# A change to a kernel

A Trainium2 kernel in Tile. Each change is traced through the code before it is run; then its result is given, and at the end why.

## The inputs

From the reference program:

~~~python
D_MODEL = 1024
BATCH = 1
SEQ = 1024
DEPTH = 1
RET_HEADS = 4
RET_QK_DIM = 128
RET_V_DIM = 256
RET_CHUNK = 128
RET_QK_W = RET_HEADS * RET_QK_DIM
RET_V_W = RET_HEADS * RET_V_DIM
NA_HEADS = 8
NA_HEAD_DIM = 64
NA_W = NA_HEADS * NA_HEAD_DIM
GRID_W = 64
NA_WIN_ROWS = 8
NA_WIN_COLS = 16
NA_Q_BLOCK_COLS = 16
NA_K_BLOCK_COLS = 32
NA_REL_ROWS = 2 * NA_WIN_ROWS - 1
NA_REL_COLS = 2 * NA_WIN_COLS - 1
D_FF = 2816
RMS_EPS = 1e-6
ROPE_BASE = 10000.0
NEG_INF = -1e30
MIX_SPLITS = (RET_QK_W, RET_QK_W, RET_V_W, RET_V_W, NA_W, NA_W, NA_W, D_MODEL, D_MODEL)
MIX_IN_W = sum(MIX_SPLITS)
kernel_name = "hybrid_retention_natten_macaron_block"
_drawn_inputs = setup_inputs
def setup_inputs(seed: int = 0) -> dict:
    key = jax.random.key(seed)
    ks = jax.random.split(key, 20)
    f32 = jnp.float32
    def w(k, shape, fan_in):
        return jax.random.normal(k, (DEPTH,) + shape, f32) * (fan_in ** -0.5)
    def gain(k):
        return 1.0 + 0.05 * jax.random.normal(k, (DEPTH, D_MODEL), f32)
    gamma0 = 1.0 - 2.0 ** (-5.0 - np.arange(RET_HEADS, dtype=np.float32))
    logit0 = jnp.asarray(np.log(gamma0 / (1.0 - gamma0)), f32)
    return {
        "x": jax.random.normal(ks[0], (BATCH, SEQ, D_MODEL), f32),
        "ffn1_pre_norm": gain(ks[1]),
        "ffn1_w_in": w(ks[2], (D_MODEL, 2 * D_FF), D_MODEL),
        "ffn1_w_out": w(ks[3], (D_FF, D_MODEL), D_FF),
        "ffn1_post_norm": gain(ks[4]),
        "mix_pre_norm": gain(ks[5]),
        "w_mix_in": w(ks[6], (D_MODEL, MIX_IN_W), D_MODEL),
        "ret_decay_fwd": logit0[None] + 0.1 * jax.random.normal(ks[7], (DEPTH, RET_HEADS), f32),
        "ret_decay_bwd": logit0[None] + 0.1 * jax.random.normal(ks[8], (DEPTH, RET_HEADS), f32),
        "na_rel_bias": 0.02 * jax.random.normal(ks[9], (DEPTH, NA_HEADS, NA_REL_ROWS, NA_REL_COLS), f32),
        "w_ret_out": w(ks[10], (RET_V_W, D_MODEL), RET_V_W),
        "w_na_out": w(ks[11], (NA_W, D_MODEL), NA_W),
        "w_mix_out": w(ks[12], (D_MODEL, D_MODEL), D_MODEL),
        "mix_post_norm": gain(ks[13]),
        "ffn2_pre_norm": gain(ks[14]),
        "ffn2_w_in": w(ks[15], (D_MODEL, 2 * D_FF), D_MODEL),
        "ffn2_w_out": w(ks[16], (D_FF, D_MODEL), D_FF),
        "ffn2_post_norm": gain(ks[17]),
    }
def setup_inputs(seed=0):
    import zlib
    import numpy as np
    out = dict(_drawn_inputs(seed))
    spreads = {}
    factors = {'na_rel_bias': 8.0, 'ffn2_post_norm': 3.635}
    for name, (base, spread) in spreads.items():
        noise = np.random.default_rng([zlib.crc32(name.encode()), seed]).standard_normal(out[name].shape)
        drawn = base * np.exp(spread * noise) if base else spread * noise
        out[name] = __import__('jax').numpy.asarray(drawn.astype(out[name].dtype))
    for name, factor in factors.items():
        out[name] = (out[name] * factor).astype(out[name].dtype)
    return out
~~~

## The kernel

This version passes the check below. Parts that the changes do not touch are left out, as marked.

~~~python
from contextlib import ExitStack
import numpy as np
import concourse.bass as bass
import concourse.tile as tile
from concourse import mybir
from concourse.masks import make_identity
from concourse._compat import with_exitstack
F32 = mybir.dt.float32
F32R = mybir.dt.float32r
AF = mybir.ActivationFunctionType
ALU = mybir.AluOpType
AX = mybir.AxisListType
PSUM = bass.MemoryType.PSUM
DRAM = bass.MemoryType.DRAM
P = 128
D = 1024
S = 1024
KT = D // P
TT = S // P
DFF = 2816
FT = DFF // P
EPS = 1e-6
RH = 4
NHP = 4
NA_FILL = (12, 2, 2)
RET_FILL = (14, 2, 2, 4, 2, 3, 0, 1, 2)
FLIP_FILL = (8, 8, 8, 8, 2)
LOADS = (0, 2, 4, 6, 9, 12, 14, 17, 20, 23, 26, 29)
NA_UNITS = ((0, 0, 0), (3, 1, 0), (1, 0, 1), (1, 0, 2), (4, 1, 1), (4, 1, 2), (2, 0, 3), (5, 1, 3))
KEY_OFF = (0, 8, 24, 32)
RET_SCALE = 128 ** -0.5
class Core:
    def __init__(self, tc, const, wpool, psum, dram):
        self.tc, self.nc = tc, tc.nc
        self.const, self.wpool, self.psum, self.dram = const, wpool, psum, dram
        nc = self.nc
        self.ident = const.tile([P, P], F32, name="ident")
        make_identity(nc, self.ident)
        self.mhalf = const.tile([P, 8], F32, name="mhalf")
        nc.gpsimd.memset(self.mhalf, -0.5)
        self.small = None
    def split(self, h, l, src, scale=None, eng=None):
        nc = self.nc
        hf = h.bitcast(F32)
        if scale is None:
            nc.scalar.copy(h, src)
            (eng or nc.vector).tensor_tensor(l, src, hf, ALU.subtract)
        else:
            nc.scalar.activation(h, src, AF.Copy, scale=scale)
            nc.vector.scalar_tensor_tensor(l, src, scale, hf, op0=ALU.mult, op1=ALU.subtract)
    def store(self, dst, src):
        self.nc.gpsimd.dma_start(dst, src)
    def raw(self, src, n=D):
        raw = self.wpool.tile([P, D], F32, tag="wraw", name="wraw", bufs=3)
        self.nc.sync.dma_start(raw[:, :n], src)
        return raw
    def piece(self, src, eng=None):
        h = self.wpool.tile([P, 512], F32R, tag="wh", name="wh", bufs=8)
        l = self.wpool.tile([P, 512], F32R, tag="wl", name="wl", bufs=8)
        self.split(h, l, src, eng=eng)
        return h, l
    def load_w(self, src):
        raw = self.raw(src)
        return [self.piece(raw[:, b * 512:(b + 1) * 512]) for b in range(2)]
    def mm3(self, ps, a, b, start, stop):
        mm = self.nc.tensor.matmul
        mm(ps, a[0], b[0], start=start, stop=False)
        mm(ps, a[0], b[1], start=False, stop=False)
        mm(ps, a[1], b[0], start=False, stop=stop)
    def bank(self, tag="ps", bufs=6):
        return self.psum.tile([P, 512], F32, tag=tag, name=tag, bufs=bufs)
    def rstd(self, ms, n):
        r = self.small.tile([P, 8], F32, tag="rstd", name="rstd", bufs=4)
        self.nc.gpsimd.tensor_tensor(r[:, :n], ms, self.mhalf[:, :n], ALU.pow)
        return r
    def norm_T(self, x, gain, t, pool, put, ss=None):
        nc = self.nc
        xn = pool.tile([P, D], F32, tag="tmp", name="tmp", bufs=3)
        if ss is None:
            ss = self.small.tile([P, 3], F32, tag="ss3", name="ss3", bufs=6)
            for b in range(2):
                bs = slice(b * 512, (b + 1) * 512)
                nc.scalar.activation(xn[:, bs], x[:, bs], AF.Square, scale=1.0 / 32.0, accum_out=ss[:, b:b + 1])
        with self.tc.high_priority(offset=100):
            nc.vector.tensor_scalar(ss[:, 2:3], ss[:, 0:1], ss[:, 1:2], EPS, ALU.add, ALU.add)
            r = self.rstd(ss[:, 2:3], 1)
        for b in range(2):
            bs = slice(b * 512, (b + 1) * 512)
            nc.vector.scalar_tensor_tensor(xn[:, bs], x[:, bs], r[:, 0:1], gain[:, bs], op0=ALU.mult, op1=ALU.mult)
        return lambda: self.flip([xn[:, :512], xn[:, 512:]], t, put)
    def flip(self, halves, t, put, tag="pt", bufs=2):
        for g, h in enumerate(halves):
            pt = self.bank(tag, bufs)
            for j in range(4):
                self.nc.tensor.transpose(pt[:, j * P:(j + 1) * P], h[:, j * P:(j + 1) * P], self.ident)
            f = put(t, g, pt.rearrange("p (k t) -> p k t", k=4))
        return f
    def proj_T(self, w, xop, nk, bank, h):
        for k in range(nk):
            ks = slice((k % 4) * P, (k % 4 + 1) * P)
            self.mm3(bank, [p[:, ks] for p in w[k // 4]], xop(k, h), k == 0, k == nk - 1)
    def out_proj(self, nk, lhs, wload, done, groups=((0, 1, 2), (3, 4, 5), (6, 7)), tail=3, lag=8, space=3):
        left = []
        def one(t, k, a, w):
            for e in [e for e in left if e[0] <= 0]:
                left.remove(e)
                f = e[1]()
                if f is not None:
                    left.append([2, f])
            for b in range(2):
                self.mm3(banks[t][b], a[t], w[b], k == 0, k == nk - 1)
            for e in left:
                e[0] -= 1
# ... lines 114 to 128 left out
class Filler:
    def __init__(self, gen):
        self.gen, self.marks = gen, set()
    def step(self):
        m = next(self.gen, "end")
        if m == "end":
            return False
        if m is not None:
            self.marks.add(m)
        return True
    def __call__(self, n):
        for _ in range(n):
            if not self.step():
                return
    def until(self, mark):
        while mark not in self.marks:
            assert self.step()
    def drain(self):
        while self.step():
            pass
class Ep:
    def __init__(self, c, pool, post, pre, half, resid, dst, put):
        self.c, self.pool, self.half, self.resid, self.dst, self.put = c, pool, half, resid, dst, put
        nc = c.nc
        self.post = pool.tile([P, D], F32, tag="gpost", name="gpost", bufs=1)
        nc.sync.dma_start(self.post, post)
        self.pre = None
        if pre is not None:
            self.pre = pool.tile([P, D], F32, tag="gpre", name="gpre", bufs=1)
            nc.sync.dma_start(self.pre, pre)
    def __call__(self, t, banks):
        c, nc = self.c, self.c.nc
        y = self.pool.tile([P, D], F32, tag="tmp", name="tmp", bufs=3)
        x = self.pool.tile([P, D], F32, tag="epx", name="epx", bufs=2)
        nc.sync.dma_start(x, self.resid(t))
        ss = c.small.tile([P, 3], F32, tag="ss3", name="ss3", bufs=6)
# ... lines 165 to 170 left out
        sx = c.small.tile([P, 3], F32, tag="ss3", name="ss3", bufs=6)
# ... lines 172 to 181 left out
class Winograd:
    NAMES = ("a11", "a12", "a22", "s1", "s2", "s3", "s4")
    def __init__(self, c, pools, tmp, bufs, spill=None):
        self.c, self.tmp, self.spill, self.s3_on_pool = c, tmp, spill, ()
        self.pools, self.bufs, self.ops = dict(zip(self.NAMES, (pools[i] for i in (0, 0, 1, 2, 2, 2, 2)))), bufs, {}
    def op(self, n):
        if n not in self.ops:
            self.ops[n] = [self.pools[n].tile([P, 4, 512], F32R, tag="x", name=f"{n}{q}",
                                              bufs=self.bufs[self.NAMES.index(n)]) for q in "hl"]
        return self.ops[n]
    def part(self, n, ts):
        return [q[:, :, ts] for q in self.op(n)]
    def put(self, t, g, pt):
# ... lines 195 to 199 left out
        def tmp():
            return self.tmp.tile([P, 4, P], F32, tag="cmb", name="cmb", bufs=4)
# ... lines 202 to 212 left out
        a21, s3 = self.a21, self.s3
        s1 = a21 if self.spill is None else tmp()
        c.split(*self.part("a22", ts), pt)
        nc.vector.tensor_tensor(s1, pt, a21, ALU.add)
        c.split(*self.part("s3", ts), s3)
        nc.vector.tensor_tensor(s3, pt, s3, ALU.subtract)
        c.split(*self.part("s1", ts), s1)
        c.split(*self.part("s2", ts), s3)
        nc.gpsimd.tensor_tensor(s3, h2, s3, ALU.subtract)
        nc.gpsimd.tensor_tensor(s3, s3, l2, ALU.add)
        return lambda: c.split(*self.part("s4", ts), s3, eng=nc.gpsimd)
def xslice(xop):
    def f(k, h):
        s = slice(h * 512, (h + 1) * 512)
        return xop[0][k // 4][:, k % 4, s], xop[1][k // 4][:, k % 4, s]
    return f
class Pairs:
    def __init__(self, c, x, srcs, held, saved=0):
        self.c, self.x, self.srcs, self.held, self.saved = c, x, srcs, held, saved
        self.begun = {}
        self.last = None
    def product(self, a, b, eng=None):
        bank = self.c.bank()
        ah, al = self.x.op(a)
        b = self.c.piece(b, eng)
        for k in range(4):
            self.c.mm3(bank, [p[:, k * P:(k + 1) * P] for p in b], (ah[:, k], al[:, k]), k == 0, k == 3)
        return bank
    def leads(self):
        for i in range(self.held):
            g = self.c.raw(self.srcs[i][0])
            self.begun[i] = []
            for j, a in enumerate(("a11", "a12")):
                self.begun[i].append(self.c.bank())
                b = self.c.piece(g[:, j * 512:(j + 1) * 512])
                ah, al = self.x.op(a)
                for k in range(4):
                    self.c.mm3(self.begun[i][j], [p[:, k * P:(k + 1) * P] for p in b], (ah[:, k], al[:, k]),
                               k == 0, k == 3)
                    yield
    def lead(self, save=None, between=(), on_pool=()):
        n = self.held + self.saved
        for i in (*range(self.held, n), *range(self.held)):
            if i in self.begun:
                continue
            g = self.c.raw(self.srcs[i][0])
            eng = self.c.nc.gpsimd if i in on_pool else None
            ps = [self.product("a11", g[:, :512], eng), self.product("a12", g[:, 512:], eng)]
            if between:
                f = between.pop(0)()
                if f is not None:
                    between.append(f)
            if i >= self.held:
                sb = [save(), save()]
                for a, b in zip(sb, ps):
                    for p, s in self.pieces(a):
                        self.c.nc.scalar.copy(p, b[:, s])
                ps = sb
            self.begun[i] = ps
    @staticmethod
    def pieces(a):
        a = a if isinstance(a, list) else [a]
        n = 512 // len(a)
        return [(p, slice(j * n, (j + 1) * n)) for j, p in enumerate(a)]
    def behind(self, e):
        if self.last is not None:
            self.c.tc.add_manual_dep(e.ins, self.last.name, mybir.DependencyInfo(
                mybir.DependencyClass.NoSync, mybir.DependencyReason.DATA), reason="order")
    def run(self, i, out, done):
        c, nc = self.c, self.c.nc
        tt = nc.vector.tensor_tensor
        g, u = (c.raw(a) for a in self.srcs[i])
        b11, b21, b12, b22 = g[:, :512], g[:, 512:], u[:, :512], u[:, 512:]
        t1, t3, t4 = b11, b12, b21
        t2 = c.wpool.tile([P, 512], F32, tag="t2", name="t2", bufs=1)
        p1 = self.begun[i][0] if i in self.begun else self.product("a11", b11)
        c11 = out(0)
        for p, s in self.pieces(p1):
            nc.scalar.copy(c11[:, s], p)
        self.behind(tt(t1, b12, b11, ALU.subtract))
        tt(t2, b22, t1, ALU.subtract)
        p6 = self.product("s2", t2)
        c12 = out(2)
        tt(c12, p6, c11, ALU.add)
        p2 = self.begun[i][1] if i in self.begun else self.product("a12", b21)
        for p, s in self.pieces(p2):
            tt(c11[:, s], p, c11[:, s], ALU.add)
        done(0)
        self.behind(tt(t3, b22, b12, ALU.subtract))
        p7 = self.product("s3", t3)
        c21 = out(1)
        self.last = tt(c21, p7, c12, ALU.add).ins
        p5 = self.product("s1", t1)
        c22 = out(3)
        tt(c22, p5, c21, ALU.add)
        tt(c12, p5, c12, ALU.add)
        done(3)
        tt(t4, b21, t2, ALU.subtract)
        p4 = self.product("a22", t4)
        tt(c21, p4, c21, ALU.add)
        done(1)
        p3 = self.product("s4", b22)
        tt(c12, p3, c12, ALU.add)
        done(2)
def ffn_in(c, pairs, pool, put):
    nc = c.nc
    for i in range(FT):
        gate = [pool.tile([P, 512], F32, tag=f"c{j}", name=f"c{j}", bufs=2) for j in range(2)]
        gt = pool.tile([P, S], F32, tag="gt", name="gt", bufs=3)
        up = gt[:, :512], gt[:, 512:]
        def done(j):
            if j < 2:
                nc.scalar.activation(gate[j], gate[j], AF.Silu)
            if j in (1, 2):
                nc.vector.tensor_tensor(up[j % 2], gate[j % 2], up[j % 2], ALU.mult)
        pairs.run(i, (*gate, *up).__getitem__, done)
        put(i, gt)
class LeftFactors:
    order = [j + h * FT // 2 for j in range(FT // 2) for h in range(2)]
    def __init__(self, c, tmp, dst):
        self.c, self.tmp, self.dst = c, tmp, dst
    def __call__(self, i, gt):
        c, eng, j = self.c, self.c.nc.gpsimd, i // 2
# ... lines 336 to 338 left out
        a11, a21, a12, a22 = self.a11, self.a21, gt[:, 512:], gt[:, :512]
        s = [self.tmp.tile([P, 4, P], F32, tag="cmb", name="cmb", bufs=4).rearrange("p k t -> p (k t)")
# ... lines 341 to 346 left out
class Blocks:
    def __init__(self, c, pools, raws):
        self.c, self.pools, self.raws, self.n = c, pools, raws, 0
    def __call__(self, src):
        p = self.pools[self.n % len(self.pools)]
        self.n += 1
        r = p.tile([P, 512], F32, tag="graw", name="graw", bufs=self.raws[p is not self.pools[0]])
        self.c.nc.sync.dma_start(r, src)
        a = [p.tile([P, 512], F32R, tag=g, name=g, bufs=self.pools.count(p)) for g in ("gh", "gl")]
        self.c.split(*a, r)
        return a
class Epilogue:
    def __init__(self, c, pool, post, pre, resid, dst, put):
        self.c, self.resid, self.dst, self.put = c, resid, dst, put
        self.src = post, pre
        self.post, self.pre = (None if g is None else pool.tile([P, D], F32, name=f"gain{i}")
                               for i, g in enumerate(self.src))
        ss = [c.small.tile([P, 6], F32, tag="ss4", name="ss4", bufs=TT) for _ in range(TT)]
        self.ss = [(s[:, :3], s[:, 3:]) for s in ss]
    def gains(self):
        for g, src in zip((self.post, self.pre), self.src):
            if g is not None:
                self.c.nc.sync.dma_start(g, src)
    def square(self, t, b, h, junk, out=None, eng=None):
        c = self.c
        c.nc.scalar.activation(junk, h, AF.Square, scale=1.0 / 16.0, accum_out=self.ss[t][0][:, b:b + 1])
        (eng or c.nc.gpsimd).tensor_tensor(h if out is None else out, h, self.post[:, b * 512:(b + 1) * 512], ALU.mult)
    def steps(self, t, x, halves):
        c, nc = self.c, self.c.nc
        ss, sx = self.ss[t]
# ... lines 377 to 394 left out
def ffn_out(c, tiles, q, blocks, w_out, gl, ep, side={}):
    nc = c.nc
    NK = FT // 2
    tt, add = nc.vector.tensor_tensor, nc.gpsimd.tensor_tensor
    spare = [t[2][:, 3] for b in tiles for t in b]
    later, rest, flips, xs = [], [], [], {}
    def quad(k, i, j):
        return tiles[i][j][k // 4][:, k % 4]
    def load(i, j, n):
        m = min(4, NK - 4 * n)
        nc.sync.dma_start(tiles[i][j][n][:, :m], w_out[2 * i + j][:, n * 2048:n * 2048 + m * 512]
                          .rearrange("p (k f) -> p k f", k=m))
    def xload(t):
        if t < 4 or ep.pre is None:
            tile = (tiles[0][1] + tiles[0][0])[t // 2]
            xs[t] = tile[:, t % 2 * 2:t % 2 * 2 + 2].rearrange("p k f -> p (k f)")
            nc.sync.dma_start(xs[t], ep.resid(t))
        else:
            xs[t] = c.raw(ep.resid(t))
    order = []
    def sub(out, a, b):
        e = nc.gpsimd.tensor_tensor(out, a, b, ALU.subtract).ins
        if order:
            c.tc.add_manual_dep(e, order[-1].name, mybir.DependencyInfo(
                mybir.DependencyClass.NoSync, mybir.DependencyReason.DATA), reason="order")
        order.append(e)
    def t1(k):
        sub(quad(k, 0, 0), quad(k, 0, 1), quad(k, 0, 0))
    def t2(k):
        sub(spare[k % 4], quad(k, 1, 1), quad(k, 0, 0))
    def t3(k):
        sub(quad(k, 0, 1), quad(k, 1, 1), quad(k, 0, 1))
    def t4(k):
        t2(k)
        sub(quad(k, 0, 0), quad(k, 1, 0), spare[k % 4])
    def p1(u, b):
        nc.scalar.copy(q[0][:, u], b)
    def p6(u, b):
        tt(q[1][:, u], b, q[0][:, u], ALU.add)
    def p5(u, b):
        nc.scalar.copy(q[2][:, u], b)
    def p7(u, b):
        tt(q[3][:, u], b, q[1][:, u], ALU.add)
        def more():
            xload(u)
            add(q[1][:, u], q[1][:, u], q[2][:, u], ALU.add)
            add(q[2][:, u], q[3][:, u], q[2][:, u], ALU.add)
            ep.square(u, 1, q[2][:, u], spare[u])
        later.extend((more, None))
    def p4(u, b):
        tt(q[3][:, u], b, q[3][:, u], ALU.add)
        ep.square(u, 0, q[3][:, u], b)
        later.extend(stages(u, (q[3][:, u], q[2][:, u])))
    def stages(t, halves):
        g = ep.steps(t, xs[t], halves)
        f = []
        return [lambda: next(g), lambda: next(g)] + [
            lambda: f.append(next(g)), lambda: f[0](*(("ps", 6) if i < 6 else ("pt", 2)))] * (ep.pre is not None)
    def p2(u, b):
        tt(q[0][:, u], b, q[0][:, u], ALU.add)
        ep.square(4 + u, 0, q[0][:, u], b)
# ... lines 456 to 471 left out
    def b11(k):
        if k < 4:
            if k % 2 == 0:
                raws.append(c.raw(w_out[0][:, k * 512:(k + 2) * 512]))
            return raws[-1][:, k % 2 * 512:k % 2 * 512 + 512]
        return quad(k, 0, 0)
# ... lines 478 to 487 left out
    def prepare(n):
        for f, n0 in zip((t1, t2, t3, t4), (8, 19, 24, 30)):
            if 0 <= n - n0 < NK:
                f(n - n0)
    def operand(n):
        if n < len(steps) and n not in operands:
            i, k = steps[n]
            operands[n] = blocks(gl[products[i][0]][:, k * 512:(k + 1) * 512]), c.piece(products[i][1](k))
    def one(u, k, a, b):
        c.mm3(banks[u], [p[:, u * P:(u + 1) * P] for p in a], b, k == 0, k == NK - 1)
# ... lines 498 to 529 left out
def stream(c, pool, src):
    def lhs(k, toks):
        n = len(toks) * P
        p0 = toks[0] * P
        raw = pool.tile([P, 384], F32, tag="graw", name="graw", bufs=2)
        h = pool.tile([P, 384], F32R, tag="gh", name="gh", bufs=3)
        l = pool.tile([P, 384], F32R, tag="gl", name="gl", bufs=3)
        c.nc.sync.dma_start(raw[:, :n], src(k)[:, p0:p0 + n])
        c.split(h[:, :n], l[:, :n], raw[:, :n])
        return {t: (h[:, j * P:(j + 1) * P], l[:, j * P:(j + 1) * P]) for j, t in enumerate(toks)}
    return lhs
def na_cores(c, pool, d, bias, fill, n0, n1, n2, side={}):
    nc = c.nc
    kop, qraw, qop, vop, ots, bts = {}, {}, {}, {}, {}, {}
    def qload(hp):
        qraw[hp] = [pool.tile([P, S], F32, tag="qraw", name="qraw", bufs=2) for _ in range(2)]
        for e in range(2):
            for half in range(2):
                nc.sync.dma_start(qraw[hp][e][64 * half:64 * half + 64], d["nq"][hp][64 * e:64 * e + 64])
    def qsplit(hp, cb):
        qop[hp, cb] = []
        for e in range(2):
            q = [pool.tile([P, 16, 16], F32R, tag=f"q{e}{p}", name=f"q{p}", bufs=2) for p in "hl"]
            c.split(*q, qraw[hp][e].rearrange("p (r c) -> p r c", c=64)[:, :, 16 * cb:16 * cb + 16], scale=0.125)
            qop[hp, cb].append([p.rearrange("p r c -> p (r c)") for p in q])
    def load(hp):
        kr = pool.tile([P, S], F32, tag="kraw", name="kraw", bufs=1)
        nc.sync.dma_start(kr, d["nk"][hp])
        kop[hp] = [pool.tile([P, S], F32R, tag=f"k{e}", name=f"k{e}", bufs=2) for e in range(2)]
        for e in range(2):
            es, es_ = slice(64 * e, 64 * e + 64), slice(64 - 64 * e, 128 - 64 * e)
            for b in range(2):
                bs = slice(b * 512, b * 512 + 512)
                c.split(kop[hp][e][es, bs], kop[hp][e][es_, bs], kr[es, bs], eng=nc.gpsimd if hp and b else None)
    def vload(hp, cb):
        vr = pool.tile([P, 4, P], F32, tag="vraw", name="vraw", bufs=1)
        vh = pool.tile([P, 4, P], F32R, tag="vh", name="vh", bufs=2)
        vl = pool.tile([P, 4, P], F32R, tag="vl", name="vl", bufs=2)
        nc.sync.dma_start(vr, d["nvg"][cb][:, :, hp * P:(hp + 1) * P].rearrange("t p d -> p t d"))
        c.split(vh, vl, vr)
        vop[hp, cb] = vh, vl
    def scores(hp, var, rg, cb):
        if (hp, var) not in bts:
            bts[hp, var] = pool.tile([P, 2, 384], F32, tag="bt", name="bt", bufs=2)
            nc.sync.dma_start(bts[hp, var], bias[hp, var])
        bt = bts[hp, var]
        s = pool.tile([P, 2, 384], F32, tag="s", name="s", bufs=2)
        st = c.small.tile([P, 6], F32, tag="nast", name="nast", bufs=4)
# ... lines 578 to 589 left out
        rc = c.small.tile([P, 2], F32, tag="ss", name="ss", bufs=4)
# ... lines 591 to 594 left out
    def flip(s):
        pth = pool.tile([P, 6, P], F32R, tag="pth", name="pth", bufs=2)
        ptl = pool.tile([P, 6, P], F32R, tag="ptl", name="ptl", bufs=2)
        for g in range(2):
            pt = c.bank("pt", 2)
            for j in range(3):
                i = 3 * g + j
                nc.tensor.transpose(pt[:, j * P:(j + 1) * P], s[:, i % 2, (i // 2) * P:(i // 2 + 1) * P], c.ident)
            c.split(pth[:, 3 * g:3 * g + 3], ptl[:, 3 * g:3 * g + 3],
                    pt[:, :384].rearrange("p (k t) -> p k t", k=3))
        return pth, ptl
    def values(hp, rg, cb, pt):
        if hp not in ots:
            ots[hp] = pool.tile([P, 16, 64], F32, tag="ot", name="ot", bufs=2)
# ... lines 609 to 620 left out
    s, pt = {}, {}
# ... lines 622 to 651 left out
class Decays:
    def __init__(self, c, pool, logits, tabs):
        nc = c.nc
        t = pool.tile([P, 8, 6], F32, name="dect")
        x = pool.tile([P, 8], F32, name="decx")
        nc.sync.dma_start(x, logits)
        a, e, z, w, s, lg = (t[:, :, i] for i in range(6))
        nc.vector.tensor_scalar(a, x, -1.0, None, ALU.mult)
        nc.vector.tensor_tensor(a, a, x, ALU.min)
        nc.scalar.activation(e, a, AF.Exp)
        nc.vector.tensor_scalar(w, e, 2.0, None, ALU.add)
        nc.vector.reciprocal(w, w)
        nc.vector.tensor_tensor(z, e, w, ALU.mult)
        nc.vector.tensor_tensor(w, z, z, ALU.mult)
        nc.vector.memset(s, 1.0 / 17.0)
        for n in (15, 13, 11, 9, 7, 5, 3, 1):
            nc.vector.tensor_tensor(s, s, w, ALU.mult)
            nc.vector.tensor_scalar(s, s, 1.0 / n, None, ALU.add)
        nc.vector.tensor_tensor(s, s, z, ALU.mult)
        nc.vector.tensor_scalar(lg, x, 0.0, None, ALU.min)
        nc.vector.scalar_tensor_tensor(lg, s, -2.0, lg, op0=ALU.mult, op1=ALU.add)
        self.lg = lg
        tb = pool.tile([P, 4], F32, name="dectb")
        nc.sync.dma_start(tb, tabs[:, 256:260])
        df = pool.tile([P, 2, P], F32, name="decd")
        nc.sync.dma_start(df.rearrange("p a b -> p (a b)"), tabs[:, :256])
        self.qd = pool.tile([P, 2, RH], F32, name="decq")
        self.kd = pool.tile([P, 2, RH], F32, name="deck")
        self.gc = pool.tile([P, 2, RH], F32, name="decg")
        self.dm = pool.tile([P, RH, P], F32, name="decm")
        for b in range(2):
            ls = lg[:, 4 * b:4 * b + 4]
            nc.vector.tensor_scalar(self.qd[:, b], ls, tb[:, b:b + 1], None, ALU.mult)
            nc.vector.tensor_scalar(self.kd[:, b], ls, tb[:, 2 + b:3 + b], None, ALU.mult)
            nc.vector.tensor_scalar(self.gc[:, b], ls, 128.0, None, ALU.mult)
        for h in range(RH):
            nc.vector.tensor_scalar(self.dm[:, h], df[:, 0], lg[:, h:h + 1], None, ALU.mult)
            nc.vector.scalar_tensor_tensor(self.dm[:, h], df[:, 1], lg[:, 4 + h:5 + h], self.dm[:, h],
                                           op0=ALU.mult, op1=ALU.add)
        for q in (self.qd, self.kd, self.gc, self.dm):
            nc.scalar.activation(q, q, AF.Exp)
        for q in (self.kd, self.dm):
            nc.vector.tensor_scalar(q, q, RET_SCALE, None, ALU.mult)
def rotate(eng, t, x, cos, sin):
    eng.tensor_tensor(t[0:64], x[64:128], sin[64:128], ALU.mult)
    eng.tensor_tensor(t[64:128], x[0:64], sin[0:64], ALU.mult)
    eng.tensor_tensor(x, x, cos, ALU.mult)
    eng.tensor_tensor(x, x, t, ALU.add)
def ret_cores(c, pool, spool, d, dec, fill, n):
    nc = c.nc
    NC = TT
    def load(h):
        raw = {}
        for q in "kq":
            raw[q] = pool.tile([P, S], F32, tag=f"{q}raw", name=f"{q}raw", bufs=1)
            nc.sync.dma_start(raw[q], d[f"r{q}"][h])
        return raw
    def split_qk(raw):
        ops = {q: [pool.tile([P, S], F32R, tag=f"{q}{p}", name=f"{q}{p}", bufs=1) for p in "hl"] for q in "kq"}
        for b in range(2):
            bs = slice(b * 512, (b + 1) * 512)
            for q in "kq":
                c.split(*[o[:, bs] for o in ops[q]], raw[q][:, bs])
        return ops
    def vchunks(h):
        vraw = {}
        def get(cc):
            if cc not in vraw:
                c0 = cc // 2 * 2
                vr = pool.tile([P, 2, 256], F32, tag="vraw", name="vraw", bufs=3)
                nc.sync.dma_start(vr, d["rv"][c0:c0 + 2, :, h * 256:(h + 1) * 256].rearrange("c p d -> p c d"))
                vraw[c0], vraw[c0 + 1] = vr[:, 0], vr[:, 1]
            v = [pool.tile([P, 256], F32R, tag=f"v{q}", name=f"v{q}", bufs=3) for q in "hl"]
            c.split(*v, vraw.pop(cc))
            return v
        return get
    def kdec(h, b, k):
        kd = [pool.tile([P, NC, P], F32R, tag=f"kd{q}", name=f"kd{q}", bufs=1) for q in "hl"]
        def half(g):
            pt = c.bank("pt", 2)
            for j in range(4):
                nc.tensor.transpose(pt[:, j * P:(j + 1) * P], k[:, (4 * g + j) * P:(4 * g + j + 1) * P], c.ident)
            c.split(*[q[:, 4 * g:4 * g + 4] for q in kd], pt.rearrange("p (k t) -> p k t", k=4),
                    scale=dec.kd[:, b, h:h + 1])
        return kd, half
    def update(h, b, kd, cc, v, old, new):
        up = c.bank()[:, :256]
        c.mm3(up, [q[:, cc] for q in kd], v, True, True)
        if old is None:
            nc.scalar.copy(new, up)
        else:
            nc.vector.scalar_tensor_tensor(new, old, dec.gc[:, b, h:h + 1], up, op0=ALU.mult, op1=ALU.add)
    def state(st, b):
        s = [pool.tile([P, 256], F32R, tag=f"s{b}{q}", name=f"s{b}{q}", bufs=2) for q in "hl"]
        c.split(*s, st)
        return s
    def scores(h, ops, cc):
        cs = slice(cc * P, (cc + 1) * P)
        sc = c.bank()[:, :P]
        c.mm3(sc, [o[:, cs] for o in ops["k"]], [o[:, cs] for o in ops["q"]], True, True)
        a = pool.tile([P, P], F32, tag="a", name="a", bufs=2)
        ap = [pool.tile([P, P], F32R, tag=f"a{q}", name=f"a{q}", bufs=2) for q in "hl"]
        nc.vector.tensor_tensor(a, sc, dec.dm[:, h], ALU.mult)
        c.split(*ap, a)
        return ap
    def norm(h, cc, cross, inner):
        y = pool.tile([P, 256], F32, tag="y", name="y", bufs=2)
        yn = pool.tile([P, 256], F32, tag="yn", name="yn", bufs=3)
# ... lines 760 to 766 left out
        ss = c.small.tile([P, 2], F32, tag="ss", name="ss", bufs=4)
        nc.scalar.activation(yn, y, AF.Square, scale=1.0 / 16.0, accum_out=ss[:, 0:1])
        nc.vector.tensor_scalar(ss[:, 1:2], ss[:, 0:1], EPS, None, ALU.add)
        r = c.rstd(ss[:, 1:2], 1)
        nc.scalar.activation(yn, y, AF.Copy, scale=r[:, 0:1])
        return yn
    def store(h, cc, yn):
        cs = slice(cc * P, (cc + 1) * P)
        rg = spool.tile([P, 2, P], F32, tag="rg", name="rg", bufs=2)
        nc.sync.dma_start(rg, d["rg"][2 * h:2 * h + 2, :, cs].rearrange("k p t -> p k t"))
        pt = c.bank("pt", 2)
        for j in range(2):
            nc.tensor.transpose(pt[:, j * P:(j + 1) * P], yn[:, j * P:(j + 1) * P], c.ident)
        nc.vector.tensor_tensor(rg, pt[:, :256].rearrange("p (k t) -> p k t", k=2), rg, ALU.mult)
        c.store(d["ry"][2 * h:2 * h + 2, :, cs].rearrange("k p t -> p k t"), rg)
    left = []
    raw = load(0)
# ... lines 784 to 786 left out
    for h in range(RH):
        fill(n[1])
        half(0)
        sb = pool.tile([P, NC, 256], F32, tag="sb", name="sb", bufs=1)
# ... lines 791 to 801 left out
        raw = load(h + 1) if h + 1 < RH else None
# ... lines 803 to 807 left out
        for cc in range(NC):
# ... lines 809 to 815 left out
            if cc < NC - 1:
                old, st = st, pool.tile([P, 256], F32, tag="st", name="st", bufs=2)
# ... lines 818 to 823 left out
            if cc > 0:
                c.mm3(cross[:, :256], q, sf, True, True)
            left.append((h, cc, norm(h, cc, cross, inner)))
            if cc < NC - 1:
                v = vget(cc + 1)
# ... lines 829 to 838 left out
@with_exitstack
def trunk_layer(ctx: ExitStack, tc, x, g1a, w1i, w1o, g1b, gma, wmt, wnv, wrv, logits, dtab, rope, bias,
                wro, wno, wmo, gmb, g2a, w2i, w2o, g2b, out):
    nc = tc.nc
    const = ctx.enter_context(tc.tile_pool(name="const", bufs=1))
    wpool = ctx.enter_context(tc.tile_pool(name="w", bufs=1))
    psum = ctx.enter_context(tc.tile_pool(name="psum", bufs=1, space=PSUM))
    dram = ctx.enter_context(tc.tile_pool(name="dram", bufs=1, space=DRAM))
    edge = ctx.enter_context(tc.tile_pool(name="edge", bufs=1, side="right"))
    c = Core(tc, const, wpool, psum, dram)
    c.small = const
    edge.tile([P, 120], F32, name="edge")
    const.tile([P, 8], F32, name="pad")
    def dt(name, shape):
        return dram.tile(shape, F32, name=name)
    gl = [{n: dt(f"g{i}{n}", [P, FT // 2 * 512]) for n in Winograd.NAMES} for i in range(2)]
    x1, x2 = dt("x1", [S, D]), dt("x2", [S, D])
    d = {
        "a21": dt("a21", [P, 4, 512]),
        "nq": dt("nq", [NHP, P, S]), "nk": dt("nk", [NHP, P, S]), "nv": dt("nv", [16, 64, 512]), "nvg": dt("nvg", [4, 4, P, 512]),
        "no": dt("no", [NHP, P, S]), "rq": dt("rq", [RH, P, S]), "rk": dt("rk", [RH, P, S]),
        "rv": dt("rv", [TT, P, D]), "rg": dt("rg", [8, P, S]), "ry": dt("ry", [8, P, S]),
        "sr": dt("sr", [8, P, S]), "sn": dt("sn", [8, P, S]), "z": dt("z", [8, P, S]), "m": dt("m", [8, P, S]),
    }
    def rows(a):
        return lambda t: a[t * P:(t + 1) * P, :]
    right, left = ExitStack(), ExitStack()
    def pool(stack, name, side="left"):
        return stack.enter_context(tc.tile_pool(name=name, bufs=1, side=side))
    apool = pool(right, "a1", "right")
    early = pool(right, "early", "right")
    wx = Winograd(c, (apool,) * 3, early, (14,) * 7)
    with tc.tile_pool(name="norm1", bufs=1) as ep:
        g = ep.tile([P, D], F32, tag="gpre", name="gpre", bufs=1)
        nc.sync.dma_start(g, g1a)
        for t in range(TT):
            xt = ep.tile([P, D], F32, tag="epx", name="epx", bufs=3)
            nc.sync.dma_start(xt, x[t * P:(t + 1) * P, :])
            f = c.norm_T(xt, g, t, ep, wx.put)()
            if f is not None:
                f()
        fin = Pairs(c, wx, [(w1i[i], w1i[FT + i]) for i in LeftFactors.order], 3, 3)
        fin.lead(lambda: early.tile([P, 512], F32, tag="lead", name="lead", bufs=6), on_pool=(3, 4, 5, 0))
    g0 = pool(left, "gl10")
    with tc.tile_pool(name="fin1", bufs=1) as fp:
        ffn_in(c, fin, fp, LeftFactors(c, early, gl[0]))
    right.close()
    spool = pool(left, "s1")
    x0pool = pool(right, "x0", "right")
    x1_stack = ExitStack()
    x1pool = pool(x1_stack, "x1", "right")
    wx = Winograd(c, (x0pool, x1pool, spool), None, (4, 4, 2, 8, 8, 8, 8), d["a21"])
    ep_stack, g_stack = ExitStack(), ExitStack()
    ep = pool(ep_stack, "ep1")
    g1 = pool(g_stack, "gl11")
    b11, b12, b21, b22 = ([p.tile([P, 4, 512], F32, tag="x", name="x", bufs=n) for p, n in q] for q in (
        ((x0pool, 4),) * 3, ((x1pool, 2), (x1pool, 2), (x0pool, 4)), ((spool, 8),) * 3, ((spool, 8),) * 3))
    q = [p.tile([P, 4, 512], F32, tag="x", name="q", bufs=n) for p, n in ((ep, 2), (ep, 2), (spool, 8), (spool, 8))]
# ... lines 897 to 901 left out
    wx.tmp = pool(g_stack, "cmb1")
    a21 = []
    def xh(t, k):
        return a21 if (t, k) == (1, 0) else wx.op(("a11", "a12", None, "a22")[2 * t + k])
    def vproj(src, groups, done):
        for toks in groups:
            banks = {t: c.bank() for t in toks}
            for k in range(KT):
                if k % 2 == 0:
                    w = ahead.pop(k // 2) if k // 2 in ahead else c.load_w(src[k // 2])
                for t in toks:
                    tt = slice((t % 4) * P, (t % 4 + 1) * P)
                    c.mm3(banks[t], [q[:, k % 4, tt] for q in xh(t // 4, k // 4)], w[k % 2], k == 0, k == KT - 1)
                    yield
            for t in toks:
                done(t, banks[t])
    evpool = []
    def ev():
        return evpool[0].tile([P, S], F32, tag="ev", name="ev", bufs=3)
    def done_nv(t, b):
        e = evpool[0].tile([P, 512], F32, tag="ev", name="ev", bufs=6 if len(evpool) == 1 else 4)
        nc.scalar.copy(e, b)
        c.store(d["nv"][2 * t:2 * t + 2].rearrange("r c d -> (r c) d"), e)
    def done_rv(j):
        def f(t, b):
            e = ev()
            nc.scalar.copy(e[:, :512], b)
            c.store(d["rv"][t][:, j * 512:(j + 1) * 512], e[:, :512])
        return f
# ... lines 931 to 936 left out
    def first():
        yield from vproj(wnv, ((0, 1, 2, 3),), done_nv)
        yield from mx.leads()
# ... lines 940 to 949 left out
    with tc.tile_pool(name="pa", bufs=1) as pa:
# ... lines 951 to 953 left out
        def half():
            return pa.tile([P, 512], F32, tag="ev", name="ev", bufs=6)
        tabs = [[pa.tile([P, 512], F32, tag="tab", name="tab", bufs=4) for _ in range(2)] for _ in range(2)]
# ... lines 957 to 959 left out
        for i, (_, _, f, g, fn) in enumerate(jobs):
            parts = {}
            def part(j):
                parts[j] = half()
                return parts[j]
            def done(j):
                h = j % 2
                if fn == "rotary":
                    rotate(turners[j], half(), parts[j], *tabs[h])
                elif fn is not None:
                    nc.scalar.activation(parts[j], parts[j], fn)
                c.store((f, g)[j // 2][:, h * 512:(h + 1) * 512], parts[j])
            mx.run(i, part, done)
            if i == 2:
                x1pool = pool(x1_stack, "x1b", "right")
                a21[:] = [x1pool.tile([P, 4, 512], F32R, name=f"a21{q}") for q in "hl"]
# ... lines 976 to 987 left out
    mix.tile([P, 40], F32, name="pad")
# ... lines 989 to 1000 left out
        hs = slice(halves[0] * 512, halves[-1] * 512 + 512)
        c.store(dst[:, hs], e[:, hs])
    def products():
# ... lines 1004 to 1014 left out
        oop = [opool.tile([P, 4, S], F32R, name=f"o{q}") for q in "hl"]
# ... lines 1016 to 1034 left out
    with tc.tile_pool(name="na", bufs=1) as na:
# ... lines 1036 to 1038 left out
    with tc.tile_pool(name="ret", bufs=1) as ret:
# ... lines 1040 to 1042 left out
    yop = [[ypool.tile([P, 4, S], F32R, tag="xy", name="xy", bufs=4) for _ in range(2)] for _ in range(2)]
# ... lines 1044 to 1051 left out
        raw = c.raw(d["ry"][k])
        c.split(yop[0][k // 4][:, k % 4], yop[1][k // 4][:, k % 4], raw)
    for i0 in (0, 3, 6):
        tiles = range(i0, min(i0 + 3, 8))
        m, z, w, banks = {}, {}, {}, {}
        for i in tiles:
            w[i] = wr.pop(i) if i in wr else c.load_w(wro[i])
            banks[i] = [c.bank() for _ in range(2)]
            for q, name, src in ((m, "m", "sr"), (z, "z", "z")):
                q[i] = ro.tile([P, S], F32, tag=name, name=name, bufs=4)
                nc.sync.dma_start(q[i], d[src][i])
        def one(i, k):
            ks = slice((k % 4) * P, (k % 4 + 1) * P)
            for h in range(2):
                c.mm3(banks[i][h], [p[:, ks] for p in w[i][k // 4]], xslice(yop)(k, h), k == 0, k == KT - 1)
# ... lines 1067 to 1080 left out
    apool = pool(a_stack, "a2", "right")
    cmb = pool(left, "cmb2")
    wx = Winograd(c, (apool,) * 3, cmb, (14,) * 7)
    wx.s3_on_pool = (4, 5)
    with tc.tile_pool(name="ep2", bufs=1) as ep:
        rest = c.out_proj(KT, stream(c, gs, lambda k: d["m"][k]), lambda k: c.load_w(wmo[k]),
                          Ep(c, ep, gmb, g2a, False, rows(x1), rows(x2), wx.put))
        fin = Pairs(c, wx, [(w2i[i], w2i[FT + i]) for i in LeftFactors.order], 3, 1)
        def save():
            return [gs.tile([P, 384], F32, tag=n, name=n, bufs=3)[:, :256] for n in ("gh", "gl")]
# ... lines 1091 to 1093 left out
    with tc.tile_pool(name="fin2", bufs=1) as fp:
# ... lines 1095 to 1099 left out
    tiles = [[[w2.tile([P, 4, 512], F32, tag="x", name="x", bufs=12) for _ in range(3)] for _ in range(2)]
             for _ in range(2)]
    with tc.tile_pool(name="out2", bufs=1) as op:
        q = [op.tile([P, 4, 512], F32, tag="q", name="q", bufs=4) for _ in range(4)]
# ... lines 1104 to 1106 left out
def _consts():
    f = np.float32
    i = np.arange(P)
    dtab = np.zeros((P, 260), f)
    dtab[:, :P] = np.maximum(i[None, :] - i[:, None], 0)
    dtab[:, P:256] = np.maximum(i[:, None] - i[None, :], 0)
    dtab[:, 256], dtab[:, 257], dtab[:, 258], dtab[:, 259] = i + 1, P - i, P - 1 - i, i
    inv = (f(1.0) / (f(10000.0) ** np.linspace(0.0, 1.0, 64, dtype=f))).astype(f)
    ang = (np.arange(S, dtype=f)[:, None] * inv[None, :]).astype(f).T
    cos, sin = np.cos(ang).astype(f), np.sin(ang).astype(f)
    rope = np.stack([np.concatenate([cos, cos]), np.concatenate([sin, -sin])], axis=1)
    return dtab, np.ascontiguousarray(rope)
def _bias_tiles(rel):
# ... lines 1120 to 1131 left out
    return out
def _tiles_T(w, k):
    return np.ascontiguousarray(w.reshape(k, P, -1, P).transpose(2, 1, 0, 3).reshape(-1, P, k * P))
def _quads(w):
    k, f = w.shape
    return np.ascontiguousarray(w.reshape(2, k // 256, P, 2, f // 2).transpose(0, 3, 2, 1, 4).reshape(4, P, -1))
def kernel(**inputs):
    import concourse.bacc as _bacc
    from concourse.bass_utils import run_bass_kernel_spmd as _run
    a = {n: np.asarray(v)[0] for n, v in inputs.items()}
    def gain(n):
        return np.ascontiguousarray(np.broadcast_to(a[n][None], (P, D)))
    wm = a["w_mix_in"]
    wt = np.concatenate([wm[:, 0:1024], wm[:, 2048:4096], wm[:, 4608:6656]], axis=1)
    dtab, rope = _consts()
    logits = np.concatenate([a["ret_decay_fwd"], a["ret_decay_bwd"]])
    wno = _tiles_T(a["w_na_out"], 4).reshape(4, 2, P, 512).transpose(0, 2, 1, 3).reshape(4, P, D)
    arrays = [
        a["x"], gain("ffn1_pre_norm"), _tiles_T(a["ffn1_w_in"], KT), _quads(a["ffn1_w_out"]),
        gain("ffn1_post_norm"), gain("mix_pre_norm"), _tiles_T(wt, KT),
        wm[:, 4096:4608].reshape(4, 2, P, 512).transpose(0, 2, 1, 3).reshape(4, P, D),
        wm[:, 1024:2048].reshape(4, 2, P, 2, 512).transpose(3, 0, 2, 1, 4).reshape(2, 4, P, D), np.broadcast_to(logits[None], (P, 8)), dtab, rope,
        _bias_tiles(a["na_rel_bias"]), _tiles_T(a["w_ret_out"], KT), wno, a["w_mix_out"].reshape(KT, P, D),
        gain("mix_post_norm"), gain("ffn2_pre_norm"), _tiles_T(a["ffn2_w_in"], KT),
        _quads(a["ffn2_w_out"]), gain("ffn2_post_norm"),
    ]
    nc = _bacc.Bacc("TRN2", target_bir_lowering=False, num_devices=1)
    feeds, args = {}, []
    for i, v in enumerate(arrays):
        v = np.ascontiguousarray(v)
        feeds[f"in_{i}_dram"] = v
        args.append(nc.dram_tensor(f"in_{i}_dram", v.shape, mybir.dt.from_np(v.dtype), kind="ExternalInput").ap())
    args.append(nc.dram_tensor("out_0_dram", (S, D), F32, kind="ExternalOutput").ap())
# ... lines 1165 to 1169 left out
~~~

## The check

Each version is built for the chip and then run in the instruction-level simulator with its race detector on. The run must end, and the outputs must be finite and agree with the reference within bounds. A version can fail by a data race, a semaphore race, a deadlock, NaN or inf, wrong values, a read of memory that it has not written, or a refusal by the build. The simulator fills memory that was never written with NaN and refuses most reads of bytes that still belong to an earlier tile. Tile gives a tile its slot at its first write; tiles of one tag take their slots in the order in which the code first writes them, while other ready work may be reordered; a deadlock over slots is found when the kernel is built.

## Change 1, to the kernel above

~~~diff
--- before.py
+++ after.py
@@ -62,11 +62,11 @@
     def load_w(self, src):
         raw = self.raw(src)
         return [self.piece(raw[:, b * 512:(b + 1) * 512]) for b in range(2)]
-    def mm3(self, ps, a, b, start, stop):
+    def mm3(self, ps, a, b, start, stop, more=False):
         mm = self.nc.tensor.matmul
-        mm(ps, a[0], b[0], start=start, stop=False)
-        mm(ps, a[0], b[1], start=False, stop=False)
-        mm(ps, a[1], b[0], start=False, stop=stop)
+        mm(ps, a[0], b[0], start=start, stop=False, skip_group_check=more)
+        mm(ps, a[0], b[1], start=False, stop=False, skip_group_check=more)
+        mm(ps, a[1], b[0], start=False, stop=stop, skip_group_check=more)
     def bank(self, tag="ps", bufs=6):
         return self.psum.tile([P, 512], F32, tag=tag, name=tag, bufs=bufs)
     def rstd(self, ms, n):
@@ -227,17 +227,26 @@
         return xop[0][k // 4][:, k % 4, s], xop[1][k // 4][:, k % 4, s]
     return f
 class Pairs:
-    def __init__(self, c, x, srcs, held, saved=0):
-        self.c, self.x, self.srcs, self.held, self.saved = c, x, srcs, held, saved
+    def __init__(self, c, x, srcs, held, saved=0, roots=None):
+        self.c, self.x, self.srcs, self.held, self.saved, self.roots = c, x, srcs, held, saved, roots
         self.begun = {}
         self.last = None
-    def product(self, a, b, eng=None):
-        bank = self.c.bank()
+    def product(self, a, b, eng=None, bank=None, start=True):
+        bank = self.c.bank() if bank is None else bank
         ah, al = self.x.op(a)
         b = self.c.piece(b, eng)
         for k in range(4):
-            self.c.mm3(bank, [p[:, k * P:(k + 1) * P] for p in b], (ah[:, k], al[:, k]), k == 0, k == 3)
+            self.c.mm3(bank, [p[:, k * P:(k + 1) * P] for p in b], (ah[:, k], al[:, k]),
+                       start and k == 0, k == 3, not start)
         return bank
+    def chain(self, i, tile, bank, eng=None, between=None):
+        g = self.c.raw(self.srcs[i][0])
+        self.product("a11", g[:, :512], eng, bank)
+        self.c.nc.scalar.copy(tile, bank)
+        if between is not None:
+            between()
+        self.product("a12", g[:, 512:], eng, bank, start=False)
+        self.begun[i] = tile, bank
     def leads(self):
         for i in range(self.held):
             g = self.c.raw(self.srcs[i][0])
@@ -285,18 +294,28 @@
         b11, b21, b12, b22 = g[:, :512], g[:, 512:], u[:, :512], u[:, 512:]
         t1, t3, t4 = b11, b12, b21
         t2 = c.wpool.tile([P, 512], F32, tag="t2", name="t2", bufs=1)
+        roots = self.roots
         p1 = self.begun[i][0] if i in self.begun else self.product("a11", b11)
         c11 = out(0)
         for p, s in self.pieces(p1):
-            nc.scalar.copy(c11[:, s], p)
+            if roots is None:
+                nc.scalar.copy(c11[:, s], p)
+            else:
+                tt(c11[:, s], p, roots[:, s], ALU.mult)
         self.behind(tt(t1, b12, b11, ALU.subtract))
         tt(t2, b22, t1, ALU.subtract)
         p6 = self.product("s2", t2)
         c12 = out(2)
         tt(c12, p6, c11, ALU.add)
-        p2 = self.begun[i][1] if i in self.begun else self.product("a12", b21)
+        if i in self.begun:
+            p2 = self.begun[i][1]
+        else:
+            p2 = self.product("a12", b21, bank=None if roots is None else p1, start=roots is None)
         for p, s in self.pieces(p2):
-            tt(c11[:, s], p, c11[:, s], ALU.add)
+            if roots is None:
+                tt(c11[:, s], p, c11[:, s], ALU.add)
+            else:
+                tt(c11[:, s], p, roots[:, s], ALU.mult)
         done(0)
         self.behind(tt(t3, b22, b12, ALU.subtract))
         p7 = self.product("s3", t3)
@@ -836,8 +855,86 @@
     for e in left:
         fill(n[8])
         store(*e)
+def first_factors(c, pool, apool, wx, fin, x, xt, gain, roots, leads):
+    nc = c.nc
+    tt, stt = nc.vector.tensor_tensor, nc.vector.scalar_tensor_tensor
+    g = pool.tile([P, KT], F32, name="gcol")
+    nc.sync.dma_start(g, gain)
+    ones = pool.tile([P, P], F32, name="ones")
+    nc.gpsimd.memset(ones, 1.0)
+    ss = pool.tile([P, 3 * TT], F32, name="ss")
+    rows = [apool.tile([P, 2, D], F32, tag="x", name="rows", bufs=10) for _ in range(4)]
+    rows = [r[:, j] for r in rows for j in range(2)]
+    for n in ("a11", "a12"):
+        wx.ops[n] = [apool.tile([P, 4, 512], F32R, tag="raw", name=f"{n}{q}", bufs=4) for q in "hl"]
+    home = {q: apool.tile([P, 4, 512], F32, tag="x", name="home", bufs=10) for q in ((0, 0), (1, 0), (1, 1), (0, 1))}
+    for n in ("s2", "s3", "s1", "a22", "s4"):
+        wx.op(n)
+    op = wx.ops
+    s3, s4 = [], []
+    def tmp():
+        return wx.tmp.tile([P, 4, P], F32, tag="cmb", name="cmb", bufs=4).rearrange("p k t -> p (k t)")
+    def load(h, j):
+        for k in range(4):
+            nc.sync.dma_start(home[h, j][:, k], xt[h, 4 * j + k])
+    def raw_split(j, n):
+        for k in range(4):
+            c.split(op[n][0][:, k], op[n][1][:, k], home[0, j][:, k], scale=g[:, 4 * j + k:4 * j + k + 1])
+    def squares(h):
+        for t in range(4 * h, 4 * h + 4):
+            nc.sync.dma_start(rows[t], x[t * P:(t + 1) * P, :])
+            for b in range(2):
+                bs = slice(b * 512, (b + 1) * 512)
+                nc.scalar.activation(rows[t][:, bs], rows[t][:, bs], AF.Square, scale=1.0 / 32.0,
+                                     accum_out=ss[:, b * TT + t:b * TT + t + 1])
+    def root(h):
+        hs = slice(4 * h, 4 * h + 4)
+        ms = ss[:, 2 * TT + 4 * h:2 * TT + 4 * h + 4]
+        tt(ms, ss[:, hs], ss[:, TT + 4 * h:TT + 4 * h + 4], ALU.add)
+        nc.vector.tensor_scalar(ms, ms, EPS, None, ALU.add)
+        r = c.rstd(ms, 4)
+        pt = c.bank("pt", 2)
+        for t in range(4):
+            rb = pool.tile([P, P], F32, tag="rb", name="rb", bufs=4)
+            nc.vector.tensor_scalar(rb, ones, r[:, t:t + 1], None, ALU.mult)
+            nc.tensor.transpose(pt[:, t * P:(t + 1) * P], rb, c.ident)
+        nc.scalar.copy(roots[h], pt)
+    def scale(h, j, k):
+        a = home[h, j][:, k]
+        stt(a, a, g[:, 4 * j + k:4 * j + k + 1], roots[h], op0=ALU.mult, op1=ALU.mult)
+    load(0, 0)
+    raw_split(0, "a11")
+    load(0, 1)
+    fin.chain(0, leads[0], c.bank(), between=lambda: raw_split(1, "a12"))
+    fin.chain(1, leads[1], c.bank())
+    squares(0)
+    root(0)
+    fin.chain(2, leads[2], c.bank())
+    squares(1)
+    root(1)
+    load(1, 0)
+    load(1, 1)
+    for i in (3, 4):
+        fin.chain(i, leads[i], c.bank())
+    fin.chain(5, leads[5], c.bank("pt", 2))
+    for k in range(4):
+        for h, j in ((0, 0), (1, 0), (1, 1)):
+            scale(h, j, k)
+        a11, a21, a22 = (home[q][:, k] for q in ((0, 0), (1, 0), (1, 1)))
+        s3.append(tmp())
+        tt(s3[k], a11, a21, ALU.subtract)
+        tt(a21, a21, a22, ALU.add)
+        tt(a11, a21, a11, ALU.subtract)
+    for k in range(4):
+        scale(0, 1, k)
+        s4.append(pool.tile([P, 512], F32, tag="s4", name="s4", bufs=4))
+        nc.gpsimd.tensor_tensor(s4[k], home[0, 1][:, k], home[0, 0][:, k], ALU.subtract)
+    for n, src in (("s2", home[0, 0]), ("s3", s3), ("s1", home[1, 0]), ("a22", home[1, 1]), ("s4", s4)):
+        for k in range(4):
+            c.split(op[n][0][:, k], op[n][1][:, k], src[k] if n in ("s3", "s4") else src[:, k],
+                    eng=nc.gpsimd if n == "s4" else None)
 @with_exitstack
-def trunk_layer(ctx: ExitStack, tc, x, g1a, w1i, w1o, g1b, gma, wmt, wnv, wrv, logits, dtab, rope, bias,
+def trunk_layer(ctx: ExitStack, tc, x, xt, g1a, w1i, w1o, g1b, gma, wmt, wnv, wrv, logits, dtab, rope, bias,
                 wro, wno, wmo, gmb, g2a, w2i, w2o, g2b, out):
     nc = tc.nc
     const = ctx.enter_context(tc.tile_pool(name="const", bufs=1))
@@ -867,18 +964,13 @@
         return stack.enter_context(tc.tile_pool(name=name, bufs=1, side=side))
     apool = pool(right, "a1", "right")
     early = pool(right, "early", "right")
-    wx = Winograd(c, (apool,) * 3, early, (14,) * 7)
+    wx = Winograd(c, (apool,) * 3, early, (10,) * 7)
+    roots = [early.tile([P, 512], F32, name="roots0")]
+    leads = [early.tile([P, 512], F32, name=f"lead{i}") for i in range(6)]
+    fin = Pairs(c, wx, [(w1i[i], w1i[FT + i]) for i in LeftFactors.order], 6, roots=roots[0])
     with tc.tile_pool(name="norm1", bufs=1) as ep:
-        g = ep.tile([P, D], F32, tag="gpre", name="gpre", bufs=1)
-        nc.sync.dma_start(g, g1a)
-        for t in range(TT):
-            xt = ep.tile([P, D], F32, tag="epx", name="epx", bufs=3)
-            nc.sync.dma_start(xt, x[t * P:(t + 1) * P, :])
-            f = c.norm_T(xt, g, t, ep, wx.put)()
-            if f is not None:
-                f()
-        fin = Pairs(c, wx, [(w1i[i], w1i[FT + i]) for i in LeftFactors.order], 3, 3)
-        fin.lead(lambda: early.tile([P, 512], F32, tag="lead", name="lead", bufs=6), on_pool=(3, 4, 5, 0))
+        roots.append(ep.tile([P, 512], F32, name="roots1"))
+        first_factors(c, ep, apool, wx, fin, x, xt, g1a, roots, leads)
     g0 = pool(left, "gl10")
     with tc.tile_pool(name="fin1", bufs=1) as fp:
         ffn_in(c, fin, fp, LeftFactors(c, early, gl[0]))
@@ -1147,7 +1239,7 @@
     logits = np.concatenate([a["ret_decay_fwd"], a["ret_decay_bwd"]])
     wno = _tiles_T(a["w_na_out"], 4).reshape(4, 2, P, 512).transpose(0, 2, 1, 3).reshape(4, P, D)
     arrays = [
-        a["x"], gain("ffn1_pre_norm"), _tiles_T(a["ffn1_w_in"], KT), _quads(a["ffn1_w_out"]),
+        a["x"], a["x"].T.reshape(KT, P, 2, 512).transpose(2, 0, 1, 3), a["ffn1_pre_norm"].reshape(KT, P).T, _tiles_T(a["ffn1_w_in"], KT), _quads(a["ffn1_w_out"]),
         gain("ffn1_post_norm"), gain("mix_pre_norm"), _tiles_T(wt, KT),
         wm[:, 4096:4608].reshape(4, 2, P, 512).transpose(0, 2, 1, 3).reshape(4, P, D),
         wm[:, 1024:2048].reshape(4, 2, P, 2, 512).transpose(3, 0, 2, 1, 4).reshape(2, 4, P, D), np.broadcast_to(logits[None], (P, 8)), dtab, rope,
~~~

### Trace

1. The diff, in order.
- `mm3` gains `more`, passed on as `skip_group_check`.
- `Pairs` gains `roots`; `product` gains `bank` and `start`; `chain` is new.
- `run` gains a roots branch: c11 is a product with `roots`, and p2 accumulates onto p1's bank.
- `first_factors` is new. It uses apool tags "x" (10 slots) and "raw" (4), the norm1 tiles gcol, ones, ss, rb and s4, tag "cmb", and banks "ps" and "pt".
- `trunk_layer` gains `xt`, roots0, six lead tiles and roots1. The old normalisation loop and `lead` call go.
- The host passes transposed x and the gain as columns.

2. `mm3` and the other callers. With `more` left out the flag is False. For `mx` and the second `fin`, `roots` is None, so `run` passes `bank=None, start=True`, copies p1 on ScalarE and adds p2, as before. These callers keep their arithmetic.

3. Host layouts. `a["x"].T.reshape(KT, P, 2, 512).transpose(2, 0, 1, 3)` has shape [2, 8, 128, 512], indexed (token half, K tile, feature, token). `xt[h, 4 * j + k]` is [128, 512] and fits `home[h, j][:, k]`. The gain reshaped (8, 128) and transposed is [128, 8]; column 4j+k holds the gains of that K tile. The arrays run x, xt, gain, w1i, and the signature runs `x, xt, g1a, w1i`. They match as far as printed; the call itself is left out.

4. Can a second accumulation be added to a bank already read? In `chain`, the a11 product starts with `start=True` at k=0: bits are cleared for the bank, 512 columns are written over 128 partitions, and all bits are set. ScalarE copies the bank to `tile`. Then a12 runs with `start=False` for k=0..3, 12 matmuls, none with the start flag. The Trainium skill's page "PSUM — Partial Sum Buffer" says a matmul without the flag adds where the bit is set, that engine reads do not alter bits, and that a synchronised read in mid-group is allowed. Each bank is a whole tile, so no other group's start clears it. The copy is traced between the products, so Tile's dependencies order matmul, copy, matmul. The bank ends as P1+P2 and the tile as P1. `skip_group_check` is True on exactly the 12 matmuls that follow a stopped group.

5. What does `run` compute? For i=0, `begun` gives (tile, bank). c11 = P1·roots; c12 = P6 + c11 reads c11 before `tt(c11[:, s], p, roots[:, s], ALU.mult)` overwrites it with (P1+P2)·roots. The old code gave P1 + P2 of normalised operands, the same quantity. For i=6, p1 is a fresh bank, read by VectorE, then extended with `b21`; t4, which overwrites b21, comes later. For i=21 the same path holds. Each VectorE operation has at most one PSUM input.

6. Winograd factors. The old `put` made s3 = a11−a21, s2 = a22−s3 and s4 = a12−s2. The new code makes `s3[k]` = a11−a21, then home(1,0) = a21+a22 = s1, then home(0,0) = s1−a11 = s2. s4 is home(0,1)−home(0,0), where home(0,1) is scaled just before. The final list pairs s2 with home(0,0), s1 with home(1,0) and a22 with home(1,1). All five carry gain and root; a11 and a12 carry only gain, and their products are scaled per token in step 5. The two scalings agree because tokens lie on the free axis of the output.

7. Are raw values still raw when split? `raw_split(0, "a11")` and, inside chain 0, `raw_split(1, "a12")` precede every `scale` in code and share the home tiles, so write-after-read is tracked. Op a12 is written by `between()` before the a12 product reads it.

8. Roots. `squares(0)` fills ss columns 0-3 and 8-11; `squares(1)` fills 4-7 and 12-15. `root(0)` sums them into 16-19, `root(1)` into 20-23, within 24 columns. Scale 1/32 squared is 1/1024, the mean; EPS is added, then pow −0.5 over four columns (mhalf has 8). `rb` holds r[token] along each row, so its transpose has r[token] in every partition. Four transposes fill 512 columns, and one copy fills `roots[h]`. Orientation and token order fit. The pow runs on GpSimd with SBUF operands only.

9. Slots of tag "x". First writes in order: home00, home01, rows 0-3, home10, home11: at most 8 of 10 live. After squares, rows free. Then s2 h/l, s3 h/l and s1 h/l bring the count to 4+6 = 10. For a22's pair, home00 is last read by s4's subtract and s2's split, and home01 by s4's subtract, all traced earlier: two slots free. For s4's pair, home10 is last read by the s1 split and home11 by the a22 split; s4 itself reads from norm1 tiles. Ten persistent operands then fill ten slots. No operand waits for something that needs it. Tag "raw" has four tiles in four slots.

10. Other slots. "cmb" holds four s3 tiles in four slots until their split; tag "s4" has four. No fifth is requested before release; LeftFactors' first four tiles wait for the s3 splits.

11. PSUM slots. Chains 0-4 hold five "ps" banks; root(0) and root(1) use "pt" and release; chain 5 holds one "pt". `run(0)` needs a bank for p6: the sixth "ps". Its read frees it, and bank 0 frees after c11's second write. For p7, p5, p4 and p3 there is then always a bank whose reader is already in line. By i=6 no leads remain, and p1 plus p6 need two. No hold-and-wait appears. `behind` ties t1 and t3 to an earlier c21 write, so the new VectorE operation before t1 makes no cycle.

12. Space. apool was 14 × 8 KiB and is now (10+4) × 8 KiB. norm1 held 28 KiB; now roots1 2, rb 2, s4 8 and under 1 KiB of small tiles. early grows by roots0, from 20 to 22 KiB, and that persists into fin1. There: apool 114688, early 22528, wpool 47104 (wraw 12288, wh 16384, wl 16384, t2 2048), fin1 20480, together 204800 bytes. Small const tiles and edge add about 1.9 KB, near 206700, against about 212,800. Pool gl10 is also open; its tiles are on left-out lines, so this total cannot be closed. About 6 KiB is left for it, where about 8 KiB was before.

13. Lifetimes. roots0 and leads live in `early`, closed by `right.close()` after fin1. roots1, `s4` and `rb` have their last readers inside the norm1 block. Every lead is written in its chain before `run` reads it. `c.small` is set before `c.rstd`.

14. Weighing. The riskiest new access is the start-less a12 product onto a bank already read and stopped; `start and k == 0, k == 3, not start`, with the bank's bits set by a11's full-width write, closes it. The only thing left open is 2 KiB more in fin1 beside the unseen gl10 tiles, which could become a build refusal. Nothing printed shows a fault, so a pass is the forecast.

Verdict before the run: it passes the check (chance of passing: 80 in 100).

### Result

The version passed the check.

## Why change 1 passed

A near version read memory that it had not written, or went out of bounds:

~~~text
RuntimeError: Attempt to read data for sbuf tensor a12h_137 (id: 25) accessed memory that's uninitialized
~~~

From that version to this one:

~~~diff
--- before.py
+++ after.py
@@ -64,9 +64,8 @@
         return [self.piece(raw[:, b * 512:(b + 1) * 512]) for b in range(2)]
     def mm3(self, ps, a, b, start, stop, more=False):
-        def mm(*q, **k):
-            self.nc.tensor.matmul(*q, **k, skip_group_check=more)
-        mm(ps, a[0], b[0], start=start, stop=False)
-        mm(ps, a[0], b[1], start=False, stop=False)
-        mm(ps, a[1], b[0], start=False, stop=stop)
+        mm = self.nc.tensor.matmul
+        mm(ps, a[0], b[0], start=start, stop=False, skip_group_check=more)
+        mm(ps, a[0], b[1], start=False, stop=False, skip_group_check=more)
+        mm(ps, a[1], b[0], start=False, stop=stop, skip_group_check=more)
     def bank(self, tag="ps", bufs=6):
         return self.psum.tile([P, 512], F32, tag=tag, name=tag, bufs=bufs)
@@ -241,8 +240,10 @@
                        start and k == 0, k == 3, not start)
         return bank
-    def chain(self, i, tile, bank, eng=None):
+    def chain(self, i, tile, bank, eng=None, between=None):
         g = self.c.raw(self.srcs[i][0])
         self.product("a11", g[:, :512], eng, bank)
         self.c.nc.scalar.copy(tile, bank)
+        if between is not None:
+            between()
         self.product("a12", g[:, 512:], eng, bank, start=False)
         self.begun[i] = tile, bank
@@ -904,7 +905,6 @@
     load(0, 0)
     raw_split(0, "a11")
-    fin.chain(0, leads[0], c.bank())
     load(0, 1)
-    raw_split(1, "a12")
+    fin.chain(0, leads[0], c.bank(), between=lambda: raw_split(1, "a12"))
     fin.chain(1, leads[1], c.bank())
     squares(0)
~~~

The easiest place to break was the order of the a12 operand's write and first read. `chain` multiplies by "a11" and then by "a12" in one call, and `raw_split(1, "a12")` is the only writer of `wx.ops["a12"]`. Dependencies follow the order in which the code traces accesses, so a read traced before its write gets no wait for it. In this version `between()` stands after the a11 product and before `self.product("a12", g[:, 512:], eng, bank, start=False)`. Chain 0 passes `between=lambda: raw_split(1, "a12")`, and `load(0, 1)` stands ahead of the chain, so the split also has its source.

The near version issued `fin.chain(0, leads[0], c.bank())` before both `load(0, 1)` and `raw_split(1, "a12")`. Its message names `a12h_137`, the high half built as `name=f"{n}{q}"`, read while uninitialised. That fits the a12 product of chain 0. The `mm` wrapper that also differs passes the same arguments and is inert.

The accumulation is sound too. The a11 product starts the bank and writes all 512 columns, and the a12 product never starts. By the Trainium skill's page "PSUM — Partial Sum Buffer", it then adds, and the ScalarE copy in between leaves the bits alone.

On a chip. No chip run of this version is shown, and a pass in the simulator leaves that open.

The trace in hindsight. The forecast was right. Step 7 decided it: "Op a12 is written by `between()` before the a12 product reads it" is exactly what the near version lacked. Step 14 ranked the start-less product as riskiest instead, a sound closure from step 4, but not where the neighbour broke. The recounts hold: 12 matmuls in each chain's a12 product, none with start, 24 columns of `ss`, ten "x" slots, and 204800 bytes for the listed pools. The result settles the space doubt of step 12, which rested on unseen gl10 tiles, and the slot orders of steps 9 to 11. Step 6's old formulas and step 3's argument match leaned partly on left-out lines.

To carry over. When a prologue is reordered so that a product starts before all operands are split, check for each operand name that its write is traced before the first product reading it, including reads hidden inside a helper that takes several operands.
